# A change to a kernel

A Trainium2 kernel in Tile. Each change is traced through the code before it is run; then its result is given, and at the end why.

## The inputs

From the reference program:

~~~python
D_MODEL = 2048
BATCH = 1
SEQ = 512
DEPTH = 1
HEAD_DIM = 128
MIX_WIDTH = D_MODEL
A_HEADS = MIX_WIDTH // (2 * HEAD_DIM)
B_HEADS = MIX_WIDTH // (2 * HEAD_DIM)
A_WIDTH = A_HEADS * HEAD_DIM
B_WIDTH = B_HEADS * HEAD_DIM
DIFF_DIM = HEAD_DIM // 2
IN_WIDTH = 3 * A_WIDTH + 3 * B_WIDTH
DILATED_CONFIGS = ((128, 1), (512, 4), (2048, 16))
ROPE_THETA = 500000.0
ROPE_FRACTION = 4
D_FF = ((-(-8 * D_MODEL // 3) + 255) // 256) * 256
Q_BLOCK = 128
RMS_EPS = 1e-6
SUBLN_EPS = 1e-5
NEG_INF = -1e30
kernel_name = 'hybrid_dilated_diff_attn_encoder_block'
_drawn_inputs = setup_inputs
def setup_inputs(seed: int = 0) -> dict:
    key = jax.random.key(seed)
    ks = jax.random.split(key, 11)
    f32 = jnp.float32
    def dense(k, shape):
        return jax.random.normal(k, shape, f32) * (shape[-2] ** -0.5)
    def gain(k, shape):
        return 1.0 + 0.02 * jax.random.normal(k, shape, f32)
    return {
        'x': jax.random.normal(ks[0], (BATCH, SEQ, D_MODEL), f32),
        'norm_attn': gain(ks[1], (DEPTH, D_MODEL)),
        'w_in': dense(ks[2], (DEPTH, D_MODEL, IN_WIDTH)),
        'lambda_qk': 0.1 * jax.random.normal(ks[3], (DEPTH, 4, DIFF_DIM), f32),
        'subln': gain(ks[4], (DEPTH, 2 * DIFF_DIM)),
        'w_out': dense(ks[5], (DEPTH, MIX_WIDTH, D_MODEL)),
        'norm_ffn': gain(ks[6], (DEPTH, D_MODEL)),
        'w_gate': dense(ks[7], (DEPTH, D_MODEL, D_FF)),
        'w_up': dense(ks[8], (DEPTH, D_MODEL, D_FF)),
        'w_down': dense(ks[9], (DEPTH, D_FF, D_MODEL)),
        'norm_final': gain(ks[10], (D_MODEL,)),
    }
def setup_inputs(seed=0):
    import zlib
    import numpy as np
    out = dict(_drawn_inputs(seed))
    spreads = {}
    factors = {'norm_attn': 2.67,
     'lambda_qk': 8.0,
     'subln': 5.097,
     'norm_ffn': 4.218,
     'norm_final': 2.864}
    for name, (base, spread) in spreads.items():
        noise = np.random.default_rng([zlib.crc32(name.encode()), seed]).standard_normal(out[name].shape)
        drawn = base * np.exp(spread * noise) if base else spread * noise
        out[name] = __import__('jax').numpy.asarray(drawn.astype(out[name].dtype))
    for name, factor in factors.items():
        out[name] = (out[name] * factor).astype(out[name].dtype)
    return out
~~~

## The kernel

This version passes the check below. Parts that the changes do not touch are left out, as marked.

~~~python
import math
from contextlib import ExitStack
import numpy as np
import concourse.bass as bass
import concourse.tile as tile
from concourse import mybir
from concourse._compat import with_exitstack
F32 = mybir.dt.float32
F32R = mybir.dt.float32r
I32 = mybir.dt.int32
AF = mybir.ActivationFunctionType
OP = mybir.AluOpType
AX = mybir.AxisListType
P = 128
S = 512
D = 2048
KT = D // P
NT = S // P
H = 8
HD = 128
FF = 5632
# ... lines 22 to 29 stand in the diff
LAM_INIT = 0.8 - 0.6 * math.exp(0.0)
MAGIC = 0x5F3759DF
SWAP_A = [(i + 16) % 32 for i in range(32)]
SWAP_B = [(i + 8) % 16 for i in range(16)] + list(range(16, 32))
A_STEPS = "r0,p0,r1,p1,,,s0,,s1,,s2,t0,s3,t1,,t2,o0,t3,,,o1"
B_LAST = "r0,p0,r1,p1,p2,,,s0,,s1,,s2,t0,s3,t1,,t2,o0,t3,,o1,,n0,,,,n1"
WARM = 10
B_STEPS = "r0,p0,r1,p1,p2,,,s0,,s1,,s2,t0,s3,t1,,t2,o0,t3,,,o1,,,n0,,,,,,n1"
@with_exitstack
def encoder_block(ctx: ExitStack, tc: tile.TileContext, io):
    nc = tc.nc
    pe, act, dve, pool = nc.tensor, nc.scalar, nc.vector, nc.gpsimd
    ctx.enter_context(tc.manual_schedule(engines={mybir.EngineType.PE}))
    def enter(name, bufs, **kw):
        return ctx.enter_context(tc.tile_pool(name=name, bufs=bufs, **kw))
    const = enter("const", 1)
    tiny = enter("tiny", 6)
    wst = enter("wst", 3)
    wsh = enter("wsh", 3)
    wsl = enter("wsl", 3)
    psum = enter("psum", 8, space=bass.MemoryType.PSUM)
    work = enter("work", 4, side="right")
    def stage(name, bufs, side="left"):
        return tc.alloc_tile_pool(name=name, bufs=bufs, side=side, reuse_waits="tile")
    bigx = stage("bigx", KT)
    half = stage("half", 16, "right")
    early = stage("early", 1, "right")
    biga = stage("biga", KT, "right")
    pools = {}
    def bank():
        return psum.tile([P, 512], F32, name="bank")
    def a_tile(dt=F32R):
        return biga.tile([P, 1024], dt, name="at")
    def x_tile(dt=F32R):
        return bigx.tile([P, 1024], dt, name="xt")
    def w_tile():
# ... lines 66 to 75 stand in the diff
    order += [io["w1"][0, 0, b] for b in range(4)]
    for h in range(2 * H):
        for b in range(2):
            order += [io["w1"][h // 2, 1 + h % 2, 2 * b + i] for i in range(2)]
            if h < 2 * H - 2:
# ... lines 81 to 90 stand in the diff
    def fetch():
# ... lines 92 to 98 stand in the diff
        for s in (slice(0, 256), slice(256, 1024)) if i == 0 else (slice(0, 1024),):
            nc.sync.dma_start(st[:, s], order[i][:, s])
            act.copy(hi[:, s], st[:, s])
            dve.tensor_sub(lo[:, s], st[:, s], hi[:, s].bitcast(F32))
            if s.stop == 256:
                load_x(0)
        ready.append((hi, lo))
    def batch():
        i = state["next"]
        state["next"] += 1
        last = LAST_OUT if i <= LAST_OUT else len(order) - 1
        while len(ready) <= min(i + (AHEAD if i else 0), last):
            fetch()
        return ready[i]
    ident = const.tile([P, P], F32, name="ident")
    ga = const.tile([P, KT], F32, name="ga")
    gf = const.tile([P, KT], F32, name="gf")
    xh = []
    def load_x(j):
        if j:
            st = a_tile(F32)
            nc.sync.dma_start(st, io["xT"][j])
        else:
            st = first_x
            nc.sync.dma_start(st[:, 512:], io["xT"][0][:, 512:])
        for i in range(2):
            k = 2 * j + i
            src = st[:, i * 512:(i + 1) * 512]
            t = x_tile()
            act.activation(t[:, :512], src, AF.Copy, scale=ga[:, k:k + 1])
            dve.scalar_tensor_tensor(t[:, 512:], src, ga[:, k:k + 1], t[:, :512].bitcast(F32),
                                     op0=OP.mult, op1=OP.subtract)
            xh.append(t)
    def rsqrt(v, n):
        nh = small(n)
        dve.tensor_scalar_mul(nh, v, -0.5)
        y = small(n)
        dve.tensor_scalar(y.bitcast(I32), v.bitcast(I32), 1, None, op0=OP.logical_shift_right)
        dve.tensor_scalar(y.bitcast(I32), y.bitcast(I32), -1, MAGIC, op0=OP.mult, op1=OP.add)
        for _ in range(3):
            t = small(n)
            if n == 1:
                dve.scalar_tensor_tensor(t, y, nh, y, op0=OP.mult, op1=OP.mult)
            else:
                dve.tensor_mul(t, y, y)
                dve.tensor_mul(t, t, nh)
            y2 = small(n)
            dve.scalar_tensor_tensor(y2, t, 1.5, y, op0=OP.add, op1=OP.mult)
            y = y2
        return y
    def spread(cols, n=NT):
        b = bank()
        for t in range(n):
            pe.transpose(b[:, t * P:(t + 1) * P], cols[:, t:t + 1].to_broadcast([P, P]), ident)
        return b
    def mm3(out, lh, ll, rh, rl, start, stop, **kw):
        pe.matmul(out, lh, rh, start=start, stop=False, **kw)
        pe.matmul(out, lh, rl, start=False, stop=False, **kw)
        pe.matmul(out, ll, rh, start=False, stop=stop, **kw)
    rstd = const.tile([P, NT], F32, name="rstd")
    tabs = {}
    def tables():
        rb = spread(rstd)
        for n in ("ca", "sa", "cb", "sb"):
            rows = 32 if n == "sa" else P
            t = early.tile([P, 512], F32, name=n)
            nc.sync.dma_start(t[:rows], io[n])
            dve.tensor_mul(t[:rows], t[:rows], rb[:rows])
            tabs[n] = t
    def first(b):
        nc.sync.dma_start(ident, io["ident"])
        ssq = const.tile([P, 2 * NT], F32, name="ssq")
        for t in range(NT):
            for j in range(2):
                xt = a_tile(F32)
                nc.sync.dma_start(xt, io["x"][t * P:(t + 1) * P, j * 1024:(j + 1) * 1024])
                act.activation(xt, xt, AF.Square, accum_out=ssq[:, 2 * t + j:2 * t + j + 1])
                yield
                yield
        v = small(NT)
        sv = ssq.rearrange("p (t j) -> p t j", j=2)
        dve.tensor_add(v, sv[:, :, 0], sv[:, :, 1])
        dve.tensor_scalar(v, v, 1.0 / D, EPS, op0=OP.mult, op1=OP.add)
        dve.tensor_copy(rstd, rsqrt(v, NT))
        keep_v(0, b)
        for _ in range(5):
            yield
        tables()
    def unit_v(p):
        b = [bank(), bank()]
        for kb in range(4):
            wh, wl = batch()
            for k4 in range(4):
                k = kb * 4 + k4
                if p == 0 and k % 2 == 0 and k < KT - 2:
                    load_x(k // 2 + 1)
                    if k == 0:
                        fetch()
                ws = slice(k4 * 256, (k4 + 1) * 256)
                for t in range(NT):
                    xs = slice(t * P, (t + 1) * P)
                    mm3(b[t // 2][:, (t % 2) * 256:(t % 2 + 1) * 256],
                        xh[k][:, xs], xh[k][:, 512 + t * P:512 + (t + 1) * P], wh[:, ws], wl[:, ws],
                        start=k == 0 and t % 2 == 0, stop=k == KT - 1, skip_group_check=True)
                yield
        if p == 0:
            side.append(first(b))
        else:
            keep_v(p, b)
    def keep_v(p, b):
        vh, vl = a_tile(), a_tile()
        for t in range(NT):
            src = b[t // 2][:, (t % 2) * 256:(t % 2 + 1) * 256]
            o = slice(t * 256, (t + 1) * 256)
            act.activation(vh[:, o], src, AF.Copy, scale=rstd[:, t:t + 1])
            dve.scalar_tensor_tensor(vl[:, o], src, rstd[:, t:t + 1], vh[:, o].bitcast(F32),
                                     op0=OP.mult, op1=OP.subtract)
        vpair[p] = (vh, vl)
    vpair = {}
    def rope(b, group):
        m, sw = w_tile(), w_tile()
# ... lines 220 to 225 left out
    def unit_qk(h):
        bq, bk = bank(), bank()
        for kb in range(4):
            wh, wl = batch()
            for k4 in range(4):
                k = kb * 4 + k4
                for j, b in enumerate((bq, bk)):
                    ws = slice(k4 * 256 + j * P, k4 * 256 + (j + 1) * P)
                    mm3(b, wh[:, ws], wl[:, ws], xh[k][:, :512], xh[k][:, 512:],
                        start=k == 0, stop=k == KT - 1)
                yield
        side.append((attend_a if h < H else attend_b)(h, bq, bk))
    def unit_head(h):
# ... lines 239 to 241 left out
        for i in range(KT):
            next(qk)
            yield
            if h < 2 * H - 2 and i % 8 == 7:
                for _ in range(4):
                    next(values_of[0])
                    yield
        for _ in qk:
            pass
        if h % 2 and h < 2 * H - 2:
            for _ in values_of[0]:
# ... lines 253 to 255 left out
    def transposed(pt, prob, qt):
        b = bank()
        for j in range(NT):
            pe.transpose(b[:, j * P:(j + 1) * P], prob[:, j * P:(j + 1) * P], ident)
        o = slice((qt % 2) * P, (qt % 2 + 1) * P)
        bv = b.rearrange("p (j q) -> p j q", j=NT)
        th = pt[0].rearrange("p (j q) -> p j q", j=NT)[:, :, o]
        tl = pt[1].rearrange("p (j q) -> p j q", j=NT)[:, :, o]
        act.copy(th, bv)
        dve.tensor_sub(tl, bv, th.bitcast(F32))
    def values(h, pt):
        vh, vl = vpair[h // 2]
        b = bank()
        for j in range(NT):
            vs = slice(j * 256 + (h % 2) * P, j * 256 + (h % 2 + 1) * P)
            ps = slice(j * 256, (j + 1) * 256)
            mm3(b[:, :256], vh[:, vs], vl[:, vs], pt[0][:, ps], pt[1][:, ps],
                start=j == 0, stop=j == NT - 1)
        return b
    def attend_a(h, *banks):
# ... lines 276 to 278 left out
        def parts(i):
            t = a_tile()
            act.copy(t[:, :512], mid[i])
            dve.tensor_sub(t[:, 512:], mid[i], t[:, :512].bitcast(F32))
            qk.append(t)
        def scores(qt):
            q, k = qk
            b = bank()
            qs = slice(qt * P, (qt + 1) * P)
            mm3(b, q[:, qs], q[:, 512 + qt * P:512 + (qt + 1) * P], k[:, :512], k[:, 512:],
                start=True, stop=True)
            e = w_tile()
            nmx, den, r = small(1), small(1), small(1)
            o = (NT - 1 - qt) * P
            dve.tensor_tensor_reduce(e, b, bias[:, o:o + 512], -1.0, 3.0e38, OP.add, OP.min, nmx)
            act.activation(e, e, AF.Exp, bias=nmx, scale=-1.0, accum_out=den)
# ... lines 295 to 301 left out
        def out(i):
            b = values(h, pts[i])
            act.copy(mixes[h][:, i * 256:(i + 1) * 256], b[:, :256])
        mixes[h] = h_tile()
        for step in A_STEPS.split(","):
            for a in step.split():
                {"r": turned, "p": parts, "s": scores, "t": turn, "o": out}[a[0]](int(a[1]))
            yield
        done.add(h)
    def attend_b(h, *banks):
        prob, pts, qk, mid = {}, {}, [], {}
        lo, hi = slice(0, 64), slice(64, 128)
        c0, c1 = slice(0, 512), slice(512, 1024)
        def turned(i):
            mid[i] = rope(banks[i], "b")
        def parts(i):
            if i == 0:
                m, q = mid[0], a_tile()
                act.copy(q[lo, c0], m[lo])
                act.copy(q[hi, c1], m[hi])
                dve.tensor_sub(q[hi, c0], m[lo], q[lo, c0].bitcast(F32))
                dve.tensor_sub(q[lo, c1], m[hi], q[hi, c1].bitcast(F32))
                qk.append(q)
            elif i == 1:
                m, kh = mid[1], a_tile()
                act.copy(kh[lo, c0], m[lo])
                act.copy(kh[hi, c1], m[hi])
                act.copy(kh[hi, c0], m[lo])
                act.copy(kh[lo, c1], m[hi])
                qk.append(kh)
            else:
                m, kh, kl = mid[1], qk[1], a_tile()
                dve.tensor_sub(kl[lo, c0], m[lo], kh[lo, c0].bitcast(F32))
                dve.tensor_sub(kl[hi, c1], m[hi], kh[hi, c1].bitcast(F32))
                act.copy(kl[hi, c0], kl[lo, c0].bitcast(F32))
                act.copy(kl[lo, c1], kl[hi, c1].bitcast(F32))
                qk.append(kl)
        def scores(qt):
# ... lines 340 to 342 left out
            for c in range(2):
                b = bank()
                qs = slice(c * 512 + qt * P, c * 512 + (qt + 1) * P)
                cs = slice(c * 512, (c + 1) * 512)
                pe.matmul(b, q[:, qs], kh[:, cs], start=True, stop=False)
                pe.matmul(b, q[:, qs], kl[:, cs], start=False, stop=True)
                dve.tensor_reduce(nmx[:, c:c + 1], b, axis=AX.X, op=OP.max, negate=True)
# ... lines 350 to 352 left out
            dve.scalar_tensor_tensor(r, r, nlam, dens[:, qt:qt + 1], op0=OP.mult, op1=OP.mult)
            dve.scalar_tensor_tensor(e[:, :512], e[:, 512:], r, e[:, :512], op0=OP.mult, op1=OP.add)
# ... lines 355 to 359 left out
        def out(i):
            b = values(h, pts[i])
            o = slice(i * 256, (i + 1) * 256)
            act.copy(mixes[h][:, o], b[:, :256])
            act.activation(sq[:, o], b[:, :256], AF.Square)
        def norm(i):
            if i == 0:
                b = bank()
                for t in range(NT):
                    pe.matmul(b[:, t:t + 1], sq[:, t * P:(t + 1) * P], ones, start=t == 0, stop=t == NT - 1,
                              skip_group_check=True)
                u, v = small(NT), small(NT)
                dve.scalar_tensor_tensor(u, dens[:, :NT], SUB_EPS, dens[:, :NT], op0=OP.mult, op1=OP.mult)
                dve.scalar_tensor_tensor(v, b[:, :NT], 1.0 / HD, u, op0=OP.mult, op1=OP.add)
                prob["r"] = rsqrt(v, NT)
            else:
                b = spread(prob["r"])
                dve.scalar_tensor_tensor(mixes[h], mixes[h], gsub, b, op0=OP.mult, op1=OP.mult)
        mixes[h] = h_tile()
        sq = w_tile()
        dens = tiny.tile([P, 2 * NT], F32, name="dens")
        for step in (B_STEPS if h < 2 * H - 1 else B_LAST).split(","):
            for a in step.split():
                {"r": turned, "p": parts, "s": scores, "t": turn, "o": out, "n": norm}[a[0]](int(a[1]))
            yield
        done.add(h)
    rest = {}
    ssq2 = const.tile([P, 16], F32, name="ssq2")
    x1t = {}
    def unit_out(c):
        xr = []
        b = [bank() for _ in range(NT)]
# ... lines 392 to 401 stand in the diff
                    nc.sync.dma_start(piece, io["x"][t * P:(t + 1) * P, c * 512:(c + 1) * 512])
                    xr.append(piece)
            for k2 in range(2):
                k = kb * 2 + k2
                if c == 0:
                    while k not in done:
                        advance()
                    m = mix_tile(k)
                    act.copy(m[:, :512], mixes[k])
                    dve.tensor_sub(m[:, 512:], mixes[k], m[:, :512].bitcast(F32))
                    mixes[k] = m
                m = mixes[k]
                ws = slice(k2 * 512, (k2 + 1) * 512)
                for t in range(NT):
                    mm3(b[t], m[:, t * P:(t + 1) * P], m[:, 512 + t * P:512 + (t + 1) * P], wh[:, ws], wl[:, ws],
                        start=k == 0, stop=k == KT - 1)
                yield
        if c == 0:
# ... lines 420 to 428 stand in the diff
            rest[t, c] = y
        side.append(turn_x(c))
    def place(i, dt=F32):
        return pools["mx"].tile([P, 1024], dt, name=f"m{i}")
    def mix_tile(k):
        if k < 10:
            return place(k, F32R)
        j, i = divmod(k - 10, 3)
        if i == 0:
            mix_tile.last = pools["mx"].tile([P, 7, 512], F32R, name=f"w{j}")
        return mix_tile.last[:, 2 * i:2 * i + 2].rearrange("p a q -> p (a q)")
# ... lines 440 to 446 stand in the diff
    x1_kept = tc.dram_tile((NT, 4, P, 512), F32, name="x1_kept")
    acts_kept = tc.dram_tile((NF, P, 512), F32, name="acts_kept")
    r2 = const.tile([P, NT], F32, name="r2")
    def turn_x(c):
        for _ in range(3 if c < 3 else 1):
            yield
        for i in range(2 * c, 2 * c + 2):
            raw = pools["mk"].tile([P, 1024], F32, name="raw").rearrange("p (a q) -> p a q", a=4)
            sums = pools["mk"].tile([P, 1024], F32, name="sums").rearrange("p (a q) -> p a q", a=4)
            for j in range(2):
                k = 2 * i + j
                q = k % 4
                b = bank()
                for n, t in enumerate((2, 3, 0, 1) if j == 0 else range(NT)):
                    pe.transpose(b[:, n * P:(n + 1) * P], rest[t, c][:, q * P:(q + 1) * P], ident)
                act.activation(raw[:, 2 * j:2 * j + 2].rearrange("p a q -> p (a q)"), b, AF.Copy,
                               scale=gf[:, k:k + 1])
                yield
            at = (pools["xa"], f"cp{i}") if i < 6 else (pools["mx"], f"w{i - 6}")
            cp = at[0].tile([P, 7, 512], F32R, name=at[1])
            dve.tensor_sub(sums[:, 0::2], raw[:, 1::2], raw[:, 0:1].to_broadcast([P, 2, 256]))
            dve.scalar_tensor_tensor(sums[:, 1], sums[:, 0], -1.0, raw[:, 3], op0=OP.mult, op1=OP.subtract)
            dve.scalar_tensor_tensor(sums[:, 3], sums[:, 1], -1.0, raw[:, 2], op0=OP.mult, op1=OP.subtract)
            for o, src in ((slice(0, 3), raw[:, 1:4]), (slice(3, 7), sums)):
                act.copy(cp[:, o, :256], src)
                dve.tensor_sub(cp[:, o, 256:], src, cp[:, o, :256].bitcast(F32))
            x1t[i] = cp
            yield
        if c == 3:
            v = small(NT)
            dve.tensor_reduce(v, ssq2.rearrange("p (t c) -> p t c", t=NT), axis=AX.X, op=OP.add)
            dve.tensor_scalar(v, v, 1.0 / D, EPS, op0=OP.mult, op1=OP.add)
            dve.tensor_copy(r2, rsqrt(v, NT))
            yield
# ... lines 481 to 567 stand in the diff
                if i:
                    yield
# ... lines 570 to 646 stand in the diff
    so_far = {}
    def finish(t, g):
        y = rest[t, g]
        jk = w_tile()
        col = ssq3[:, t * 4 + g:t * 4 + g + 1]
        act.activation(jk, y, AF.Square, accum_out=col)
        dve.tensor_mul(y, y, gfin[g // 2][:, (g % 2) * 512:(g % 2 + 1) * 512])
        v = small(1)
        dve.scalar_tensor_tensor(v, col, 1.0 / D, so_far.get(t, epsc), op0=OP.mult, op1=OP.add)
        so_far[t] = v
        if g == 3:
            r = rsqrt(v, 1)
            for c in range(4):
                if c % 2:
                    act.activation(rest[t, c], rest[t, c], AF.Copy, scale=r)
                else:
                    dve.tensor_scalar_mul(rest[t, c], rest[t, c], r)
                nc.sync.dma_start(io["out"][t * P:(t + 1) * P, c * 512:(c + 1) * 512], rest[t, c])
    side = []
    def advance():
        for g in list(side):
            try:
                next(g)
            except StopIteration:
                side.remove(g)
    def drive(unit, rate=1):
        for _ in unit:
            for _ in range(rate):
                advance()
    warm = w_tile().bitcast(mybir.dt.bfloat16)[:, :512]
    dve.memset(warm, 0.0)
    wb = bank()
    for i in range(WARM):
        pe.matmul(wb, warm[:, :P], warm, start=i == 0, stop=i == WARM - 1)
    epsc = const.tile([P, 1], F32, name="epsc")
    dve.memset(epsc, EPS)
    act.activation(small(1), epsc, AF.Exp)
    first_x = a_tile(F32)
    nc.sync.dma_start(first_x[:, :512], io["xT"][0][:, :512])
    nc.sync.dma_start(ga, io["ga"])
    drive(unit_v(0))
    bias = early.tile([P, 896], F32, name="bias")
    nc.sync.dma_start(bias, io["bias"])
    nc.sync.dma_start(gf, io["gf"])
    gsub = const.tile([P, 1], F32, name="gsub")
    nc.sync.dma_start(gsub, io["subln"])
    dve.tensor_scalar_mul(gsub, gsub, 1.0 - LAM_INIT)
    ones = const.tile([P, 1], F32, name="ones")
    dve.memset(ones, 1.0)
    lam = w_tile()[:, :4 * 64]
    nc.sync.dma_start(lam, io["lambda_qk"].to_broadcast([P, 256]))
    dots = const.tile([P, 2], F32, name="dots")
    for i in range(2):
        dve.tensor_mul(lam[:, i * 128:i * 128 + 64], lam[:, i * 128:i * 128 + 64], lam[:, i * 128 + 64:i * 128 + 128])
        dve.tensor_reduce(dots[:, i:i + 1], lam[:, i * 128:i * 128 + 64], axis=AX.X, op=OP.add)
    act.activation(dots, dots, AF.Exp)
    nlam = const.tile([P, 1], F32, name="nlam")
    dve.tensor_sub(nlam, dots[:, 1:2], dots[:, 0:1])
    dve.tensor_scalar_add(nlam, nlam, -LAM_INIT)
    for h in range(2 * H):
        drive(unit_head(h))
    bigx.release()
    pools["mx"] = stage("mx", 1)
    for c in range(4):
# ... lines 711 to 727 stand in the diff
    x = f["x"][0]
    a = {"x": x, "xT": np.ascontiguousarray(x.T.reshape(8, 2, P, S).transpose(0, 2, 1, 3)).reshape(8, P, 1024)}
    a["ga"] = np.ascontiguousarray(f["norm_attn"][0].reshape(KT, P).T)
    a["gf"] = np.ascontiguousarray(f["norm_ffn"][0].reshape(KT, P).T)
    a["subln"] = f["subln"].reshape(P, 1)
    a["gfin"] = f["norm_final"].reshape(1, D)
    a["lambda_qk"] = f["lambda_qk"].reshape(1, 256)
    w = f["w_in"][0].reshape(4, 4, P, 2, 3, 4, 2, HD)
    w1 = np.empty((2, 4, 3, 4, P, 4, 2, HD), np.float32)
    w1[:, :, 0] = w[:, :, :, :, 2].transpose(3, 4, 0, 2, 1, 5, 6)
    for h in range(2):
        w1[:, :, 1 + h] = w[:, :, :, :, :2, :, h].transpose(3, 5, 0, 2, 1, 4, 6)
    a["w1"] = w1.reshape(H, 3, 4, P, 1024)
    a["w2"] = np.ascontiguousarray(
        f["w_out"][0].reshape(8, 2, P, 4, 512).transpose(3, 0, 2, 1, 4)).reshape(4, 8, P, 1024)
    pair = lambda w, j: w.reshape(NP, 2, P, NF, P)[:, j].transpose(2, 1, 0, 3).reshape(NF, P, 1024)
# ... lines 744 to 750 stand in the diff
        c, s = np.cos(ang.astype(np.float64)), np.sin(ang.astype(np.float64))
        cc = np.concatenate([c, c, np.ones((dim - rot, S))]) * dim ** -0.25
        ss = np.concatenate([-s, s, np.zeros((dim - rot, S))]) * dim ** -0.25
        return cc.astype(np.float32), ss.astype(np.float32)
    ca, sa = rope(32, 128)
    cb, sb = rope(16, 64)
    a["ca"], a["sa"] = ca, np.ascontiguousarray(sa[:32])
    a["cb"], a["sb"] = np.concatenate([cb, cb]), np.concatenate([sb, sb])
    dist = np.abs(np.arange(896)[None, :] - 384 - np.arange(P)[:, None])
    count = (dist <= 64).astype(np.float64)
    count += (dist <= 256) & (dist % 4 == 0)
    count += (dist <= 1024) & (dist % 16 == 0)
    a["bias"] = np.where(count > 0, np.log(np.maximum(count, 1)), -1e30).astype(np.float32)
    a["ident"] = np.eye(P, dtype=np.float32)
    return a
def _build(arrays):
    import concourse.bacc as bacc
    nc = bacc.Bacc("TRN2", target_bir_lowering=False, num_devices=1, dynamic_dma_scratch_size=1024)
    io = {n: nc.dram_tensor(n, a.shape, mybir.dt.from_np(a.dtype), kind="ExternalInput").ap()
          for n, a in arrays.items()}
    io["out"] = nc.dram_tensor("out", (S, D), F32, kind="ExternalOutput").ap()
    with tile.TileContext(nc) as tc:
        encoder_block(tc, io)
    return nc
def kernel(**inputs):
    from concourse.bass_utils import run_bass_kernel_spmd as run
    arrays = _layout({k: np.asarray(v) for k, v in inputs.items()})
    nc = _build(arrays)
    r = run(nc, [arrays], core_ids=[0])
    return r.results[0]["out"].reshape(1, S, D)
~~~

## The check

Each version is built for the chip and then run in the instruction-level simulator with its race detector on. The run must end, and the outputs must be finite and agree with the reference within bounds. A version can fail by a data race, a semaphore race, a deadlock, NaN or inf, wrong values, a read of memory that it has not written, or a refusal by the build. The simulator fills memory that was never written with NaN and refuses most reads of bytes that still belong to an earlier tile. Tile gives a tile its slot at its first write; tiles of one tag take their slots in the order in which the code first writes them, while other ready work may be reordered; a deadlock over slots is found when the kernel is built.

## Change 1, to the kernel above

~~~diff
--- before.py
+++ after.py
@@ -22,8 +22,9 @@
 NF = FF // P
 CF = 4
 NCH = NF // CF
-HC = (NCH - 1) // 2
 NP = KT // 2
+CHUNKS = [range(1 + 4 * c, min(5 + 4 * c, 20)) for c in range(5)]
+DN = 4
 LAST_OUT = 4 * 8 + 2 * H * 6 - 1
 EPS = 1e-6
 SUB_EPS = 1e-5
@@ -66,10 +67,8 @@
         return work.tile([P, 512], F32, name="wk")
     def h_tile():
         return half.tile([P, 512], F32, name="hf")
-    def y_tile():
-        return pools["ys"].tile([P, 512], F32, name="y")
-    def c_tile():
-        return pools["acts"].tile([P, 1024], F32R, name="ac")
+    def y_tile(dt=F32):
+        return pools["ys"].tile([P, 1024], dt, name="y")
     def small(n):
         return tiny.tile([P, n], F32, name=f"sm{n}")
     order = []
@@ -81,10 +80,8 @@
                 order.append(io["w1"][h // 2 + 1, 0, 2 * (h % 2) + b])
     for c in range(4):
         order += [io["w2"][c, b] for b in range(8)]
-    for p in range(2):
-        for g in range(4):
-            order += [io["w4"][c, g, b] for c in range(p * HC, (p + 1) * HC) for b in range(2)]
-    order += [io["w4"][NCH - 1, g, b] for g in range(4) for b in range(2)]
+    order += [io["w4"][0, g, 0] for g in range(4)]
+    order += [io["w4"][1, g, b] for g in range(4) for b in range(2)]
     ready = []
     state = {"next": 0}
     AHEAD = 1
@@ -92,7 +89,7 @@
         i = len(ready)
         st = wst.tile([P, 1024], F32, name="st")
         if i >= len(order) - 8:
-            hi, lo = c_tile(), c_tile()
+            hi, lo = last_pair(i - len(order) + 8)
         else:
             hi = wsh.tile([P, 1024], F32R, name="hi")
             lo = wsl.tile([P, 1024], F32R, name="lo")
@@ -392,10 +389,10 @@
         for kb in range(8):
             wh, wl = batch()
             if c == 3 and kb == 4:
-                load_gu(0)
+                load_unit(0)
             if c == 3 and kb == 7:
                 for n in PRODUCTS[:2]:
-                    make_gu(0, n)
+                    make(0, n)
             if kb == 6:
                 for t in range(NT):
                     piece = w_tile()
@@ -420,9 +417,11 @@
             after_attention()
         if c == 3:
             for n in PRODUCTS[2:4]:
-                make_gu(0, n)
+                make(0, n)
         for t in range(NT):
-            y = y_tile()
+            if t % 2 == 0:
+                pair = y_tile()
+            y = pair[:, (t % 2) * 512:(t % 2 + 1) * 512]
             dve.tensor_add(y, b[t], xr[t])
             act.activation(xr[t], y, AF.Square, accum_out=ssq2[:, t * 4 + c:t * 4 + c + 1])
             act.dma_start(x1_kept[t, c], y)
@@ -440,7 +439,7 @@
     def after_attention():
         for p in (biga, early, half):
             p.release()
-        pools["ys"] = stage("ys", 5, "right")
+        pools["ys"] = stage("ys", 3, "right")
         pools["mk"] = stage("mk", 1, "right")
         pools["xa"] = stage("xa", 1, "right")
         pools["rb2"] = pools["mk"].tile([P, 512], F32, name="rb2")
@@ -481,87 +480,110 @@
             yield
             b = spread(r2)
             dve.tensor_copy(pools["rb2"], b)
-    acts = {}
-    PRODUCTS = ("11", "s2", "s3", "s1", "12", "22", "s4")
+    PRODUCTS = ("11", "s3", "s2", "12", "s1", "22", "s4")
     OPERAND = {"11": 0, "12": 1, "s4": 2, "s1": 3, "s2": 4, "s3": 5, "22": 6}
-    made, raws, ring = [], {}, [0]
-    at = [0]
-    def load_gu(f):
-        w = {}
-        for j, n in enumerate(("11", "22", "21", "12")):
-            if n == "21":
-                w[n] = wst.tile([P, 1024], F32, name="st")
+    UNITS = [("gu", f) for f in range(NF)] + [("dn", c, u) for c in range(len(CHUNKS)) for u in range(DN)]
+    made, raws, ring, at, limit = [], {}, [0], [0], [NF * 7]
+    combos = tc.dram_tile((NF // 2, P, 7, 512), F32, name="combos")
+    def width(i):
+        return 1024 if UNITS[i][0] == "gu" else 256 * len(CHUNKS[UNITS[i][1]])
+    def load_unit(i):
+        w, n = {}, width(i)
+        src = io["w3"][UNITS[i][1]] if UNITS[i][0] == "gu" else io["w5"][UNITS[i][2], UNITS[i][1]]
+        for name, j in (("11", 0), ("21", 2), ("22", 1), ("12", 3)):
+            if name == "21":
+                w[name] = wst.tile([P, 1024], F32, name="st")[:, :n]
             else:
-                w[n] = place(at[0] % 6)
+                w[name] = place(at[0] % 6)[:, :n]
                 at[0] += 1
-            nc.sync.dma_start(w[n], io["w3"][f, j])
-        raws[f] = w
-    def make_gu(f, n):
-        if n == "11":
-            if f + 1 < NF:
-                load_gu(f + 1)
-        w = raws[f]
-        if n == "s2":
-            w["s3"] = wst.tile([P, 1024], F32, name="st")
+            nc.sync.dma_start(w[name], src[j][:, :n])
+        raws[i] = w
+    def make(i, name):
+        n = width(i)
+        if i not in raws:
+            load_unit(i)
+        w = raws[i]
+        if name == "s3":
+            w["s3"] = wst.tile([P, 1024], F32, name="st")[:, :n]
             dve.tensor_add(w["s3"], w["11"], w["21"])
+        elif name == "s2":
             w["s1"] = w["21"]
             dve.tensor_add(w["s1"], w["21"], w["22"])
             w["s2"] = w["11"]
             dve.tensor_add(w["s2"], w["s1"], w["11"])
-        elif n == "s4":
+        elif name == "12" and i + 1 < len(UNITS) and (i + 1) * 7 < limit[0]:
+            load_unit(i + 1)
+        elif name == "s4":
             w["s4"] = w["s2"]
             dve.tensor_add(w["s4"], w["s2"], w["12"])
-        i = ring[0]
+        j = ring[0]
         ring[0] += 1
-        j = i % 5
-        hi = place(6 + j, F32R) if j < 2 else wsh.tile([P, 1024], F32R, name="hi")
-        lo = place(8 + j, F32R) if j < 2 else wsl.tile([P, 1024], F32R, name="lo")
-        act.copy(hi, w[n])
-        dve.tensor_sub(lo, w[n], hi.bitcast(F32))
+        if i < NF - 1:
+            j = j % 5 if j % 5 < 2 else None
+        else:
+            j = None if j % 4 else 0
+        hi = wsh.tile([P, 1024], F32R, name="hi") if j is None else place(6 + j, F32R)
+        lo = wsl.tile([P, 1024], F32R, name="lo") if j is None else place(8 + j, F32R)
+        act.copy(hi[:, :n], w[name])
+        dve.tensor_sub(lo[:, :n], w[name], hi[:, :n].bitcast(F32))
         made.append((hi, lo))
-    def made_gu(f, i):
-        while len(made) <= min(f * 7 + i + (3 if f or i else 0), NF * 7 - 1):
-            make_gu(*divmod_gu(len(made)))
-        return made[f * 7 + i]
-    def divmod_gu(j):
-        return j // 7, PRODUCTS[j % 7]
+    def make_to(k):
+        while len(made) <= min(k, limit[0] - 1):
+            make(len(made) // 7, PRODUCTS[len(made) % 7])
+    def product_of(i, j, ahead=3):
+        make_to(i * 7 + j + ahead)
+        return made[i * 7 + j]
+    def split(dst, src):
+        act.copy(dst[:, :, :256], src)
+        dve.tensor_sub(dst[:, :, 256:], src, dst[:, :, :256].bitcast(F32))
+    four = {}
     def unit_gu(f):
-        al, be, gm, de = bank(), bank(), bank(), bank()
-        into = {"11": al, "s2": be, "s3": gm, "s1": de, "12": al, "22": gm, "s4": de}
-        left, right = slice(0, 256), slice(256, 512)
-        u2, t = w_tile(), w_tile()
-        both = pools["mk"].tile([P, 1024], F32, name=("raw", "sums")[f % 2]).rearrange("p (h n q) -> p h n q", h=2, n=2)
-        g, up = y_tile(), y_tile()
+        apart = f == 0
+        al, be, gm = bank(), bank(), bank()
+        de = bank() if apart else al
+        into = {"11": al, "s3": gm, "s2": de, "12": be, "s1": de, "22": gm, "s4": de}
+        first, second = slice(0, 256), slice(256, 512)
+        a, b, g = w_tile(), w_tile(), w_tile()
+        s1, u2, q7, c11 = a[:, first], a[:, second], b[:, first], b[:, second]
+        if f % 2 == 0:
+            four["raw"] = pools["mk"].tile([P, 1024], F32, name="raw").rearrange("p (a q) -> p a q", a=4)
+        raw = four["raw"]
+        out = (raw[:, 1], raw[:, 0]) if f % 2 == 0 else (raw[:, 2], raw[:, 3])
         def product(i, pairs):
             n = PRODUCTS[i]
-            wh, wl = made_gu(f, i)
-            o = into[n]
+            wh, wl = product_of(f, i, 3 - i if len(pairs) == 6 else 3)
+            o = into[n][:, first]
             for p in pairs:
                 x = x1t[p][:, OPERAND[n]]
                 ws = slice(p * P, (p + 1) * P)
-                pe.matmul(o, wh[:, ws], x, start=p == 0 and i < 4, stop=False, skip_group_check=True)
-                pe.matmul(o[:, left], wl[:, ws], x[:, left], start=False, stop=p == NP - 1, skip_group_check=True)
+                mm3(o, wh[:, ws], wl[:, ws], x[:, :256], x[:, 256:],
+                    start=p == 0 and n in ("11", "s3", "12") + ("s2",) * apart,
+                    stop=p == NP - 1, skip_group_check=True)
         def after(i):
             if i == 0:
-                act.copy(u2, al)
+                act.copy(s1, al[:, first])
             elif i == 1:
-                dve.tensor_add(u2, be, u2)
+                act.copy(q7, gm[:, first])
+            elif i == 2 and apart:
+                dve.tensor_add(u2, de[:, first], s1)
+                dve.tensor_add(q7, q7, s1)
             elif i == 2:
-                dve.tensor_add(t, gm, u2)
+                act.copy(u2, al[:, first])
             elif i == 3:
-                dve.tensor_add(both[:, 1].rearrange("p n q -> p (n q)"), de, t)
+                dve.tensor_add(c11, be[:, first], s1)
             elif i == 4:
-                act.copy(up[:, left], al[:, right])
-                dve.tensor_add(up[:, left], al[:, left], up[:, left])
+                dve.tensor_add(g[:, second], de[:, first], q7)
             elif i == 5:
-                dve.tensor_add(both[:, 0].rearrange("p n q -> p (n q)"), gm, u2)
-                dve.tensor_add(g.rearrange("p (h q) -> p h q", h=2), both[:, :, 0], both[:, :, 1])
+                dve.tensor_add(g[:, first], gm[:, first], u2)
                 dve.tensor_mul(g, g, pools["rb2"])
                 act.activation(g, g, AF.Silu, scale=-1.0)
-            elif i == 6:
-                dve.tensor_add(t, de, u2)
-                dve.tensor_add(up[:, right], t[:, left], t[:, right])
-        if f == 0:
+                dve.tensor_mul(out[0], c11, g[:, first])
+            elif apart:
+                dve.tensor_add(s1, de[:, first], s1)
+                dve.tensor_mul(out[1], s1, g[:, second])
+            else:
+                dve.tensor_mul(out[1], al[:, first], g[:, second])
+        if apart:
             for i in range(4):
                 product(i, range(6))
                 yield
@@ -570,77 +592,186 @@
                     yield
             while side:
                 advance()
-            for i in range(4):
-                product(i, range(6, 8))
-                after(i)
-                yield
-        else:
-            for i in range(4):
-                product(i, range(8))
-                after(i)
-                yield
-        for i in range(4, 7):
-            product(i, range(8))
+        for i in range(7):
+            product(i, range(6, 8) if apart and i < 4 else range(8))
             after(i)
             if f == NF - 1 and i == 4:
-                for n in range(2):
-                    act_tile(n)
-                    fetch()
+                act_tile(0, place(7, F32R))
+                act_tile(1, place(9, F32R))
+                fetch()
             yield
-        dve.tensor_mul(g, g, up)
-        nc.sync.dma_start(acts_kept[f], g)
-    def act_tile(f):
+        if f // 2 in CHUNKS_ALL:
+            if f % 2:
+                keep_combos(f // 2, raw)
+        else:
+            for h in range(2):
+                nc.sync.dma_start(acts_kept[f][:, h * 256:(h + 1) * 256], out[h])
+    CHUNKS_ALL = [p for c in CHUNKS for p in c]
+    def keep_combos(i, raw):
+        sums = pools["mk"].tile([P, 1024], F32, name="sums").rearrange("p (a q) -> p a q", a=4)
+        dve.tensor_sub(sums[:, 0::2], raw[:, 1::2], raw[:, 0:1].to_broadcast([P, 2, 256]))
+        dve.scalar_tensor_tensor(sums[:, 1], sums[:, 0], -1.0, raw[:, 3], op0=OP.mult, op1=OP.subtract)
+        dve.scalar_tensor_tensor(sums[:, 3], sums[:, 1], -1.0, raw[:, 2], op0=OP.mult, op1=OP.subtract)
+        for o, src in ((0, raw[:, 1:3]), (2, raw[:, 3:4]), (3, sums[:, 0:2]), (5, sums[:, 2:4])):
+            n = src.shape[1]
+            y = y_tile(F32R).rearrange("p (n q) -> p n q", n=2)[:, :n]
+            split(y, src)
+            nc.sync.dma_start(combos[i][:, o:o + n], y.bitcast(F32))
+    acts, acc, ops = {}, {}, {}
+    nr2 = const.tile([P, NT], F32, name="nr2")
+    def act_tile(f, a=None):
         if f not in acts:
-            src = y_tile()
+            src = wst.tile([P, 1024], F32, name="st")[:, :512]
             nc.sync.dma_start(src, acts_kept[f])
-            a = pools["mk"].tile([P, 1024], F32R, name=("raw", "sums")[f]) if f < 2 else c_tile()
             act.copy(a[:, :512], src)
             dve.tensor_sub(a[:, 512:], src, a[:, :512].bitcast(F32))
             acts[f] = a
         return acts[f]
-    def load_rest():
-        for t in range(NT):
-            for c in range(4):
-                y = pools["rest"].tile([P, 512], F32, name=f"rest{t}{c}")
-                nc.sync.dma_start(y, x1_kept[t, c])
-                rest[t, c] = y
+    def places_for_acc():
+        for l in range(2):
+            acc[0, l] = y_tile()
+        acc[1, 0] = y_tile()
+        acc[1, 1] = pools["mk"].tile([P, 1024], F32, name="sums")
+        acc[2, 0] = pools["mk"].tile([P, 1024], F32, name="raw")
+        w = pools["mx"].tile([P, 7, 512], F32, name="w1")
+        for j, k in enumerate(((2, 1), (3, 0), (3, 1))):
+            acc[k] = w[:, 2 * j:2 * j + 2].rearrange("p a q -> p (a q)")
+    def load_operands(c, some=slice(None)):
+        for i in CHUNKS[c][some]:
+            n = (i - 1) % 7
+            t = (pools["xa"], f"cp{n}") if n < 6 else (pools["mx"], "w0")
+            ops[i] = t[0].tile([P, 7, 512], F32R, name=t[1])
+            pool.dma_start(ops[i].bitcast(F32), combos[i])
+    def unit_first():
+        places_for_acc()
+        load_operands(0)
+        dve.tensor_scalar_mul(nr2, r2, -1.0)
+        for u in range(DN):
+            wh, wl = batch()
+            if u == 3:
+                limit[0] = len(UNITS) * 7
+                make_to(NF * 7 + 2)
+            b = [bank() for _ in range(NT)]
+            for f in range(2):
+                ws = slice(f * 512, (f + 1) * 512)
+                for t in range(NT):
+                    mm3(b[t], acts[f][:, t * P:(t + 1) * P], acts[f][:, 512 + t * P:512 + (t + 1) * P],
+                        wh[:, ws], wl[:, ws], start=f == 0, stop=f == 1)
+                yield
+            for t in range(NT):
+                o = acc[u, t // 2][:, (t % 2) * 512:(t % 2 + 1) * 512]
+                act.copy(o[:, :256], b[t][:, :256])
+                act.activation(o[:, 256:], b[t][:, 256:], AF.Copy, scale=-1.0)
+    def unit_dn(c, u):
+        pairs = CHUNKS[c]
+        apart = c > 0 and u == 0
+        if u == 0 and c > 0:
+            load_operands(c, slice(3, None))
+        if u == 1 and c + 1 < len(CHUNKS):
+            load_operands(c + 1, slice(0, 3))
+        i0 = NF + c * DN + u
+        al, be, gm = bank(), bank(), bank()
+        de = bank() if apart else al
+        into = {"11": al, "s3": gm, "s2": de, "12": be, "s1": de, "22": gm, "s4": de}
+        s1, u2 = w_tile(), w_tile()
+        r = {(h, l): acc[u, l - 1].rearrange("p (t h q) -> p t h q", t=2, h=2)[:, :, h - 1]
+             for h in (1, 2) for l in (1, 2)}
+        def flat(x):
+            return x.rearrange("p (t q) -> p t q", t=2)
+        def add(h, l, x):
+            dve.tensor_add(r[h, l], flat(x), r[h, l])
+        def product(i, some):
+            n = PRODUCTS[i]
+            wh, wl = product_of(i0, i, 3 - i if some is early else 3)
+            for p in some:
+                x = ops[p][:, OPERAND[n]]
+                ws = slice((p - pairs[0]) * 256, (p - pairs[0] + 1) * 256)
+                for t in range(2):
+                    mm3(into[n][:, t * 256:(t + 1) * 256], x[:, t * P:(t + 1) * P],
+                        x[:, 256 + t * P:256 + (t + 1) * P], wh[:, ws], wl[:, ws],
+                        start=p == pairs[0] and t == 0 and n in ("11", "s3", "12") + ("s2",) * apart,
+                        stop=p == pairs[-1], skip_group_check=True)
+        def after(i):
+            if i == 0:
+                act.copy(s1, al)
+            elif i == 1:
+                add(2, 2, gm)
+            elif i == 2 and apart:
+                dve.tensor_add(u2, de, s1)
+                add(2, 2, s1)
+                add(1, 2, s1)
+            elif i == 2:
+                act.copy(u2, al)
+            elif i == 3:
+                add(1, 1, be)
+                add(1, 1, s1)
+            elif i == 4:
+                add(2, 2, de)
+                add(2, 1, u2)
+            elif i == 5:
+                add(2, 1, gm)
+            else:
+                add(1, 2, de)
+        early = pairs[:3]
+        if apart:
+            for i in range(4):
+                product(i, early)
+                yield
+        for i in range(7):
+            product(i, pairs[3:] if apart and i < 4 else pairs)
+            after(i)
+            if i0 == len(UNITS) - 1 and i == 3:
+                prepare_last()
+            yield
+        if c == len(CHUNKS) - 1:
+            for t in range(2):
+                add_x1(t, u)
+    def add_x1(t, u):
+        x1 = w_tile()
+        nc.sync.dma_start(x1, x1_kept[t, u])
+        y = rest[t, u] = acc[u, t // 2][:, (t % 2) * 512:(t % 2 + 1) * 512]
+        for h, r in enumerate((r2, nr2)):
+            s = slice(h * 256, (h + 1) * 256)
+            dve.scalar_tensor_tensor(y[:, s], y[:, s], r[:, t:t + 1], x1[:, s], op0=OP.mult, op1=OP.add)
+    late = []
+    def late_tile():
+        n = len(late)
+        if n % 3 == 0:
+            late_tile.last = pools["xa"].tile([P, 7, 512], F32R, name=f"cp{(0, 1, 5, 2, 3)[n // 3]}")
+        late.append(late_tile.last[:, 2 * (n % 3):2 * (n % 3) + 2].rearrange("p a q -> p (a q)"))
+        return late[-1]
+    def last_pair(i):
+        if 2 <= i < 5:
+            return wsh.tile([P, 1024], F32R, name="hi"), wsl.tile([P, 1024], F32R, name="lo")
+        return late_tile(), late_tile()
+    def prepare_last():
+        for f in range(NF - CF, NF):
+            act_tile(f, late_tile())
+        load_gfin()
+        fetch()
+        fetch()
     def to_rest(t, g, b):
         dve.scalar_tensor_tensor(rest[t, g], b, r2[:, t:t + 1], rest[t, g], op0=OP.mult, op1=OP.add)
-    def unit_dn(p, g):
-        b = [bank() for _ in range(NT)]
-        fs = range(p * HC * CF, (p + 1) * HC * CF)
-        for f in fs:
-            if f % 2 == 0:
-                w = batch()
-            if g == 0:
-                act_tile(min(f + 1, fs[-1]))
-            elif g == 3:
-                act_tile(min(fs[-1] + 1 + (f - fs[0]) // 5, NF - 1))
-            a = act_tile(f)
-            ws = slice((f % 2) * 512, (f % 2 + 1) * 512)
-            for t in range(NT):
-                mm3(b[t], a[:, t * P:(t + 1) * P], a[:, 512 + t * P:512 + (t + 1) * P],
-                    w[0][:, ws], w[1][:, ws], start=f == fs[0], stop=f == fs[-1])
-            yield
-        for t in range(NT):
-            to_rest(t, g, b[t])
     def unit_last():
         w = [batch() for _ in range(8)]
         for t in range(NT):
             for g in range(4):
                 b = bank()
                 for f in range(CF):
-                    a, (wh, wl) = act_tile((NCH - 1) * CF + f), w[g * 2 + f // 2]
+                    a, (wh, wl) = acts[NF - CF + f], w[g * 2 + f // 2]
                     ws = slice((f % 2) * 512, (f % 2 + 1) * 512)
                     mm3(b, a[:, t * P:(t + 1) * P], a[:, 512 + t * P:512 + (t + 1) * P],
                         wh[:, ws], wl[:, ws], start=f == 0, stop=f == CF - 1)
                 yield
+                if t < 2:
+                    add_x1(2 + t, g)
                 to_rest(t, g, b)
                 finish(t, g)
     gfin = []
     def load_gfin():
+        gains = pools["mx"].tile([P, 7, 512], F32, name="w0")
         for j in range(2):
-            t = c_tile().bitcast(F32)
+            t = gains[:, 2 * j:2 * j + 2].rearrange("p a q -> p (a q)")
             nc.sync.dma_start(t, io["gfin"][:, j * 1024:(j + 1) * 1024].to_broadcast([P, 1024]))
             gfin.append(t)
     ssq3 = const.tile([P, 16], F32, name="ssq3")
@@ -711,17 +842,12 @@
         drive(unit_out(c), 2 if c == 0 else 1)
     for f in range(NF):
         drive(unit_gu(f))
-    for n in ("mx", "xa"):
-        pools[n].release()
-    pools["acts"] = stage("acts", 28)
-    pools["rest"] = stage("rest", 1, "right")
-    load_rest()
-    for p in range(2):
-        for g in range(4):
-            drive(unit_dn(p, g))
-    load_gfin()
+    drive(unit_first())
+    for c in range(len(CHUNKS)):
+        for u in range(DN):
+            drive(unit_dn(c, u))
     drive(unit_last())
-    for n in ("acts", "rest", "mk", "ys"):
+    for n in ("mx", "xa", "mk", "ys"):
         pools[n].release()
 def _layout(inputs):
     f = {k: np.ascontiguousarray(v) for k, v in inputs.items()}
@@ -744,7 +870,13 @@
     up, gate = f["w_up"][0], f["w_gate"][0]
     a["w3"] = np.ascontiguousarray(np.stack([pair(up, 0), pair(gate, 1), pair(gate, 0), pair(up, 1)], axis=1))
     a["w4"] = np.ascontiguousarray(
-        f["w_down"][0].reshape(NCH, 2, 2, P, 4, 512).transpose(0, 4, 1, 3, 2, 5)).reshape(NCH, 4, 2, P, 1024)
+        f["w_down"][0].reshape(NCH, 2, 2, P, 4, 512).transpose(0, 4, 1, 3, 2, 5)[[0, NCH - 1]]).reshape(2, 4, 2, P, 1024)
+    wd = f["w_down"][0].reshape(NF // 2, 2, P, DN, 2, 256)
+    w5 = np.zeros((DN, len(CHUNKS), 4, P, 4, 256), np.float32)
+    for c, pairs in enumerate(CHUNKS):
+        for j, (row, col) in enumerate(((0, 0), (1, 1), (1, 0), (0, 1))):
+            w5[:, c, j, :, :len(pairs)] = wd[pairs.start:pairs.stop, col, :, :, row].transpose(2, 1, 0, 3)
+    a["w5"] = w5.reshape(DN, len(CHUNKS), 4, P, 1024)
     def rope(rot, dim):
         inv = np.power(500000.0, -np.arange(0, rot, 2) / rot).astype(np.float32)
         ang = np.arange(S, dtype=np.float32)[None, :] * inv[:, None]
~~~

### Trace

1. Hunks in order.
- Constants: `HC` goes; `CHUNKS` = pairs 1-4, 5-8, 9-12, 13-16, 17-19; `DN = 4`.
- `y_tile` becomes [P,1024]; `c_tile` goes.
- `order`: the `w4` part shrinks to 4 + 8 batches.
- `fetch`: the last 8 batches use `last_pair`.
- `unit_out`: `load_unit`/`make` renames; two `y` halves share one tile.
- `ys`: 5 bufs of 2 KiB become 3 of 4 KiB.
- `make`, `unit_gu`: new product order, tags `m0`-`m9`, `st`, `hi`, `lo`, three or four banks, DRAM `combos`.
- New `keep_combos`, `unit_first`, `unit_dn`, `add_x1`, `late_tile`; a DMA from `pool`.
- Driver: pools `acts`, `rest` go.
- `_layout`: `w4` cut to two chunks, new `w5`.

2. Space. Only `ys` grows, 10 to 12 KiB per partition. The pool sizes in that phase: wst/wsh/wsl 36, work 8, mx 10×4+2×14 = 68, xa 6×14 = 84, mk 4+4+2 = 10, ys 12: 218 KiB. With `dynamic_dma_scratch_size=1024` the limit is about 224−1 KiB, so bytes: 223232, plus const (ident 512, ga/gf 128, ssq 32, rstd 32, ssq2/ssq3 128, r2/nr2 64, five scalars 160: about 1056) plus tiny (6 bufs × a few 32 B tags, about 770): about 225060 of 228352. It fits.

3. `ys` slots in `unit_out`. c=0 takes slots A, B; c=1's first pair takes C, its second needs A, freed by `turn_x(0)`, whose transposes are issued during c=1's 16 yields. For c=3 the readers in `turn_x(3)` run inside `unit_gu(0)`, which takes no `y_tile`. No cycle.

4. Raw weight tags. `load_unit` takes three `place(at % 6)`: unit i+1 uses m3-m5 while unit i holds m0-m2. Tag `st` (3 bufs): "21"(i), "s3"(i) (dead after its split), "21"(i+1) loaded at "12". "21"(i) holds s1 until product "s1" is made, before s3(i+1). At most three live. In c=3: "21"(0) at kb 4, fetch at kb 5 and 6 rotate through the other two, "s3" at kb 7. In-place order: s3 reads 11 and 21 before "s2" overwrites both; "11" was split earlier. "s4" overwrites s2 after its split. Sound.

5. `hi`/`lo` ring for unit 0. `make(0,"11")`→m6, "s3"→m7, "s2"→wsh, "12"→wsh. The early pass has ahead `3 - i`, so `make_to(3)` each time: nothing new. Second pass: i=0 `make_to(3)`, then `product_of(0,1,3)` makes product 4 into the third wsh slot, product 5 into m6 at i=2 after "11" finished. For i ≥ 43, `j = None if j % 4 else 0` gives four slots with lookahead 3: product k+3 reuses the slot of k−1, whose matmuls are already issued. In `apart` units of `unit_dn` four products are live, four slots exist, and product 4 is made only after product 0's late pass. With c=4, `pairs[3:]` is empty and `product_of` still runs; harmless.

6. Transition at f=43. Ring indices 301-307; `limit` 308 stops lookahead. `act_tile(0, place(7))` at i=4: the last m7 use was ring ≤300, consumed. `fetch()` there takes a wsh slot: made 305, 306, 307 are wsh unless a multiple of 4; 304 is m6, so 305, 306, 307 fill all three wsh slots. At i=4 the product is 301+4 = 305, already issued; the fetch takes its slot. It closes.

7. `unit_first`. u=0 fetches batch 1 (ahead 1), with 306, 307 consumed; u=2 fetches batch 3. At u=3 `batch()` has i = len−9, `min(i+1, last)` fetches index len−8, `last_pair(0)` → two `late_tile()` calls → `pools["xa"].tile(name="cp0")`. But `load_operands(0)` has already put ops[1] in `cp0` (n = 0), one buffer, to be read by `unit_dn(0,0..3)`. Question: does the late tile wait for cp0 while blocking those readers?

8. The late tile's first write, `act.copy(hi, st)`, needs ops[1] released, after `unit_dn(0,3)`. Only PE is manually scheduled, and other ready work may be reordered, so later ACT and DVE work can pass. What it pins: one `st` slot holds that batch until the copy runs. Two `st` slots remain. Need per unit: "21"(i), s3(i) transient, then "21"(i+1) at "12" while "21"(i) lives until "s1". Two live at that point; s3(i+1) comes after s1(i) is split. Two slots suffice for chunk 0.

9. Follow cp0 further. After chunk 0 the late tile gets cp0 (it is written earlier in code than ops[8]) and holds it until `unit_last` reads `w[0]`. `load_operands(c+1, slice(0,3))` at c=1, u=1 loads pairs 9-11; pair 8 is loaded at c=1, u=0 by `slice(3, None)`: n = (8−1) % 7 = 0, tag `cp0`. ops[8] therefore waits for the late tile's release, which follows `unit_last`'s matmuls. Those stand on PE, in manual order, behind `unit_dn(1,0)`'s late pass over pair 8, and `to_rest` also needs `acc` complete. That is a cycle, provided the fetch really occurs at u=3.

10. Check the count. `batch()`: `while len(ready) <= min(i + AHEAD, last): fetch()`, `last = len(order)-1` once i > LAST_OUT. Lines 81-90 print `AHEAD = 1`. LAST_OUT = 32+96−1 = 127. `order`: 4 + 16×4 + 14×2 + 32 = 128 entries, then 12: length 140. Agreement with the constant. `unit_first` uses i = 128..131. At i=131, `min(132,139)` = 132, so index 132 = len−8 is fetched, and `i >= len(order) - 8` selects `last_pair(0)`; `2 <= 0 < 5` is false, so `late_tile()` runs with n=0, tag `cp0`. The diff leaves `batch` unchanged. `limit[0]` guards only `make_to` and the `load_unit(i + 1)` in `make`. The early fetch is confirmed.

11. Would the intended sequence avoid it? In `prepare_last` late tiles 0-3 go to cp0, cp1 during chunk 4 (pairs 17-19 use cp2, cp3, cp4), which shows cp0 was meant to be taken only then. As written it is taken twenty units earlier. Pair 15 (n = 0) meets the same wall.

12. Remaining places. The shared bank: `start` on "11" only, s2/s1/s4 accumulate onto it in `al`, reads between are ordered by Tile; in `unit_dn` `start` at t=0 clears the bank's bits and t=1 overwrites, as the Trainium skill's "PSUM — Partial Sum Buffer" states for disjoint columns. For non-apart units i=4 adds al = 11+s2+s1 to q7; for apart, q7 already holds s1: consistent. `pool.dma_start` moves F32 to a bitcast F32 view, DRAM to SBUF; each DMA is 128 rows; whether the F32R consumer check accepts it is builder behaviour that the Trainium skill does not say. `combos[1..19]` are all written; `acts_kept` for 0, 1, 40-43 fully written.

13. Weighing. The cp0 cycle of steps 9-10 holds on every schedule and is found at build time. A refusal over the float32r DMA view or the small scratch could come earlier but rests on unknown builder behaviour. The forecast is a deadlock over the slot `cp0`.

Verdict before the run: it deadlocks (chance of passing: 6 in 100).

### Result

The version deadlocked.

~~~text
DeadlockException: Deadlock detected!
Tile cp4_20266 (needed by I-20267, InstDMACopy from kernel.py::644) is waiting for a slot of tag 'cp4' (without tag= or offset=, a tile's tag is its name) of pool 'xa' (bufs=1); all of that tag's slots are held by cp4_18688.
Tile cp5_20494 (needed by I-20495, InstDMACopy from kernel.py::644) is waiting for a slot of tag 'cp5' (without tag= or offset=, a tile's tag is its name) of pool 'xa' (bufs=1); all of that tag's slots are held by cp5_18690.
Tile w0_20496 (needed by I-20497, InstDMACopy from kernel.py::644) is waiting for a slot of tag 'w0' (without tag= or offset=, a tile's tag is its name) of pool 'mx' (bufs=1); all of that tag's slots are held by w0_18692.
Tile m1_19606 (needed by I-19607, InstDMACopy from kernel.py::499) is waiting for a slot of tag 'm1' (without tag= or offset=, a tile's tag is its name) of pool 'mx' (bufs=1); all of that tag's slots are held by m1_19149.
Tile m0_19602 (needed by I-19603, InstDMACopy from kernel.py::499) is waiting for a slot of tag 'm0' (without tag= or offset=, a tile's tag is its name) of pool 'mx' (bufs=1); all of that tag's slots are held by m0_19145.
Tile m5_19831 (needed by I-19832, InstDMACopy from kernel.py::499) is waiting for a slot of tag 'm5' (without tag= or offset=, a tile's tag is its name) of pool 'mx' (bufs=1); all of that tag's slots are held by m5_19377.
Tile m4_19829 (needed by I-19830, InstDMACopy from kernel.py::499) is waiting for a slot of tag 'm4' (without tag= or offset=, a tile's tag is its name) of pool 'mx' (bufs=1); all of that tag's slots are held by m4_19375.
Tile m6_19462 (needed by I-19464, InstTensorCopy from kernel.py::527) is waiting for a slot of tag 'm6' (without tag= or offset=, a tile's tag is its name) of pool 'mx' (bufs=1); all of that tag's slots are held by m6_19271.
[cut]
~~~

## Trying a fix

Steps 9 and 10 found this. Waiting `cp4_20266`, `cp5_20494` and `w0_20496` are pairs 12 to 14, behind chunk 1, which lacks pair 8's `cp0`; the list is cut before any `cp0` line. `batch()` must stop at batch 131, leaving 132 to `prepare_last`.

~~~diff
--- before.py
+++ after.py
@@ -104,5 +104,5 @@
         i = state["next"]
         state["next"] += 1
-        last = LAST_OUT if i <= LAST_OUT else len(order) - 1
+        last = next(e for e in (LAST_OUT, len(order) - 9, len(order) - 1) if i <= e)
         while len(ready) <= min(i + (AHEAD if i else 0), last):
             fetch()
~~~

At i=131 the bound becomes 131, so `cp0` passes from pair 1 to 8 to 15 before the first late tile. `prepare_last` then takes late tiles 0 to 7 and `unit_last` tiles 8 to 13, within the fifteen that five names give. No space is added. The remaining risk is a fault hidden until now: the float32r operands loaded by `pool.dma_start`, or its 1024-byte scratch. A pass is likelier than not. Chance of passing: 70 in 100.

The patched version passed the check.

The patched version passed, so the build found an order for every slot, and the outputs held with the float32r loads from `pool`; the patched version was not run on a chip. The patch cures the fault and adds no more order than needed. It gives up only the early fetch of batch 132 at i = 131, which could not finish before pair 1 left `cp0`. The printed code shows no other place to mend.

## Why change 1 failed

The rule is Tile's: tiles of one tag are first written in code order. With one slot, a tile that is written early in the code and read late bars the later tiles of its tag until its last reader has run. TensorE's manual order puts that reader behind work that needs one of them.

The old `batch` line was safe because the last eight batches went to `c_tile()` in the 28-slot pool `acts`, where no operand of an earlier unit waited for the same slot.

On a chip. The build stops while the instructions are being ordered, so no program exists and nothing reaches a chip.

The trace in hindsight. Steps 9 and 10 decided it and hold: the unchanged lookahead makes the fetch, and pair 8 waits behind the late tile. Step 2 says that only `ys` grows, but the new constant `nr2` adds a little too, as its own sum counts. It rested on an assumed limit and an approximate size of `tiny`, and step 12 left the float32r `pool.dma_start` open. The patched version keeps both unchanged and passed, so the check accepts them. Pair 15's wait in step 11 is the same fault and goes with the repair.

To carry over. When a change moves prefetched tiles onto a one-slot tag that other tiles also use, work out by index the trip on which the unchanged lookahead first writes such a tile. Then check whether a later tile of that tag is needed before the prefetched tile's last reader.
